# A change to a kernel

A Trainium2 kernel in Tile for eight cores. Each change is traced through the code before it is run; then its result is given, and at the end why.

## The inputs

From the reference program:

~~~python
D_MODEL = 1024
BATCH = 1
SEQ = 256
DEPTH = 1
DN_HEADS = 4
DN_HEAD_DIM = 128
DN_WIDTH = DN_HEADS * DN_HEAD_DIM
DN_CONV = 4
DN_CHUNK = 64
MB_HEADS = 8
MB_HEAD_DIM = 64
MB_WIDTH = MB_HEADS * MB_HEAD_DIM
MB_BLOCK = 256
MB_TOPK = 3
MB_QCHUNK = 32
N_BRANCH = 2
IN_COLS = 4 * DN_WIDTH + 2 * DN_HEADS + 4 * MB_WIDTH + N_BRANCH * D_MODEL
NORM_EPS = 1e-6
kernel_name = 'hybrid_deltanet_moba_gated_block'
_drawn_inputs = setup_float32
def setup_float32(seed: int = 0) -> dict:
    key = jax.random.key(0)
    ks = jax.random.split(key, 16)
    nrm = jax.random.normal
    d = D_MODEL
    dt = jnp.exp(jax.random.uniform(ks[9], (DEPTH, DN_HEADS), minval=np.log(1e-3), maxval=np.log(1e-1)))
    return {
        'x': nrm(ks[0], (BATCH, SEQ, d), jnp.float32),
        'c': nrm(ks[1], (BATCH, d), jnp.float32),
        'w_ada': nrm(ks[2], (DEPTH, d, 3 * d), jnp.float32) * (0.5 * d ** -0.5),
        'b_ada': nrm(ks[3], (DEPTH, 3 * d), jnp.float32) * 0.1,
        'g_pre': 1.0 + 0.02 * nrm(ks[4], (DEPTH, d), jnp.float32),
        'g_post': 1.0 + 0.02 * nrm(ks[5], (DEPTH, d), jnp.float32),
        'w_in': nrm(ks[6], (DEPTH, d, IN_COLS), jnp.float32) * d ** -0.5,
        'conv_w': nrm(ks[7], (DEPTH, DN_CONV, 3 * DN_WIDTH), jnp.float32) * DN_CONV ** -0.5,
        'a_log': jnp.log(jax.random.uniform(ks[8], (DEPTH, DN_HEADS), minval=1.0, maxval=16.0)),
        'dt_bias': dt + jnp.log(-jnp.expm1(-dt)),
        'dn_norm_g': 1.0 + 0.02 * nrm(ks[10], (DEPTH, DN_HEAD_DIM), jnp.float32),
        'w_proj_dn': nrm(ks[11], (DEPTH, DN_WIDTH, d), jnp.float32) * DN_WIDTH ** -0.5,
        'w_proj_mb': nrm(ks[12], (DEPTH, MB_WIDTH, d), jnp.float32) * MB_WIDTH ** -0.5,
        'w_out': nrm(ks[13], (DEPTH, d, d), jnp.float32) * d ** -0.5,
    }
def setup_float32(seed=0):
    import zlib
    import numpy as np
    out = dict(_drawn_inputs(seed))
    spreads = {}
    factors = {'g_pre': 5.577, 'g_post': 60.422, 'dn_norm_g': 27.069}
    for name, (base, spread) in spreads.items():
        noise = np.random.default_rng([zlib.crc32(name.encode()), seed]).standard_normal(out[name].shape)
        drawn = base * np.exp(spread * noise) if base else spread * noise
        out[name] = jnp.asarray(drawn.astype(out[name].dtype))
    for name, factor in factors.items():
        out[name] = (out[name] * factor).astype(out[name].dtype)
    return out
def setup_inputs():
    return {k: jnp.asarray(v).astype(jnp.bfloat16) for k, v in setup_float32(0).items()}
~~~

## The kernel

This version passes the check below.

~~~python
import math
import numpy as np
import ml_dtypes
from concourse import mybir
import concourse.bass as bass
ALL8 = ("core_a", "core_b", "hbm")
AF = mybir.ActivationFunctionType
OP = mybir.AluOpType
AX = mybir.AxisListType
ET = mybir.EngineType
BF = mybir.dt.bfloat16
F16 = mybir.dt.float16
F32 = mybir.dt.float32
EPS = 1e-6
NEG = -1e30
def input_shard_spec():
    return {"w_ada": (None, ALL8, None), "c": (None, ALL8)}
def _const_pack():
    p = np.arange(128)
    P, F = p[:, None], p[None, :]
    ident = np.eye(128)
    mi = np.where(P > F, NEG, 0.0)
    m16s = ((P // 16) == (F // 16)) & (F > P)
    moff = (P // 16) < (F // 16)
    blk = (P % 32) == (F % 32)
    sel = np.zeros((128, 2, 128))
    for b in range(2):
        for j in range(4):
            sel[2 * j + b, b, 32 * j:32 * j + 32] = 1.0
    return (np.concatenate([ident, mi, m16s, moff], axis=1).astype(ml_dtypes.bfloat16),
            np.concatenate([ident, sel.reshape(128, 256), blk], axis=1).astype(np.float32))
def _core_pack():
    t = np.zeros((8, 2, 8), np.float32)
    for c in range(8):
        for tap in range(4):
            for b in range(2):
                row = b * 4 + tap
                ident_blk = (c % 2 == 1) and b == 0
                t[c, 0, row] = 0.0 if ident_blk else 1.0
                t[c, 1, row] = (1.0 if tap == 3 else 0.0) if ident_blk else 0.0
    return t.reshape(8, 16)
def kernel(tc, ins, outs):
    nc = tc.nc
    pk, pf = _const_pack()
    cpk = nc.inline_tensor(pk, name="cpk")
    cpf = nc.inline_tensor(pf, name="cpf")
    cpc = nc.inline_tensor(_core_pack(), name="cpc")
    with tc.sbuf_pool(name="sb", bufs=1) as sb, tc.psum_pool(name="ps", bufs=1) as pp, \
            tc.manual_schedule(engines={ET.PE, ET.Activation, ET.DVE, ET.SP}):
        _body(tc, nc, ins, outs, cpk, cpf, cpc, sb, pp)
def _body(tc, nc, ins, outs, cpk, cpf, cpc, sb, pp):
    G = [list(range(8))]
    out = outs[0]
    V, A, PE, PL, SP = nc.vector, nc.scalar, nc.tensor, nc.gpsimd, nc.sync
    def ps(bank, shape, dt=F32):
        return pp.tile(shape, dt, name=f"ps{bank}", tag=f"ps{bank}")
    def T(shape, dt, name):
        return sb.tile(shape, dt, name=name)
    def mm(o, l, r, start=True, stop=True, **kw):
        PE.matmul(o, lhsT=l, rhs=r, start=start, stop=stop, **kw)
    def ts(o, i, s1, s2=None, op0=OP.mult, op1=None, eng=None):
        kw = {} if op1 is None else {"op1": op1}
        (eng or V).tensor_scalar(out=o, in0=i, scalar1=s1, scalar2=s2, op0=op0, **kw)
    def tt(o, a, b, op, eng=None):
        return (eng or V).tensor_tensor(out=o, in0=a, in1=b, op=op)
    stt = V.scalar_tensor_tensor
    act = A.activation
    def bcast(dst, src, stream, rearrange=None, repeat=None, **kx):
        with tc.collective(replica_groups=G, shared_outs=[dst], sems=1, stream=stream) as cc:
            kw = {"rearrange": rearrange} if rearrange else {"repeat": repeat}
            inc = cc.remote_dma_broadcast_einops(dst, src, remote_sem=cc.sems[0], **kw, **kx)
            cc.wait_inc(cc.sems[0], inc, acquire=[dst])
            return cc
    win = ins["w_in"][0]
    wz = T([128, 512], BF, "wz")
    V.memset(wz[:], 0.0)
    xt = T([128, 2, 1024], BF, "xt")
    A.preload_act_table_set("natural_log_exp_and_others")
    for t in range(2):
        SP.dma_start(out=xt[:, t, :], in_=ins["x"][0, 128 * t:128 * t + 128, :])
    cf = T([128, 512], F32, "cf")
    cb = T([128, 512], BF, "cb")
    A.dma_start(out=cb[:, 0:256], in_=cpk[:, 0:256])
    cc_ = T([128, 1], BF, "cc_")
    A.dma_start(out=cc_[:], in_=ins["c"][0].rearrange("(p o) -> p o", o=1))
    vr = T([128, 128], BF, "vr")
    A.dma_start(out=vr[0:24, :], in_=ins["b_ada"][0].rearrange("(k p) -> k p", p=128))
    wada = T([128, 3072], BF, "wada")
    SP.dma_start(out=wada[:, 0:2048], in_=ins["w_ada"][0, :, 0:2048])
    ald = T([128, 2, 4], BF, "ald")
    A.dma_start(out=ald[:, 0, :], in_=ins["a_log"][0:1, :].to_broadcast([128, 4]))
    psp = SP.partition_id()
    SP.dma_start(out=vr[24:32, :], in_=ins["g_pre"][0].rearrange("(k p) -> k p", p=128))
    wabs = T([128, 8], BF, "wabs")
    SP.dma_start(out=wabs[:], in_=win[bass.ds(psp * 128, 128), 2048:2056])
    wdn = T([128, 8, 2, 128], BF, "wdn")
    hsp = (psp // 2) * 128
    off1 = (psp % 2) * 512 + hsp + 512
    off = ((psp % 2) * 1536 + hsp, off1)
    cwr = T([128, 8], BF, "cwr")
    cpt = T([128, 16], F32, "cpt")
    def ldn(b, lo, hi):
        return SP.dma_start(out=wdn[:, lo:hi, b, :],
                            in_=win[128 * lo:128 * hi, bass.ds(off[b], 128)].rearrange("(k p) c -> p k c", p=128))
    ldn(1, 0, 4)
    ldn(1, 4, 8)
    for b in (1, 0):
        SP.dma_start(out=cwr[:, 4 * b:4 * b + 4],
                     in_=ins["conv_w"][0][:, bass.ds((hsp, off1)[b], 128)].rearrange("t p -> p t"))
    SP.dma_start(out=ald[:, 1, :], in_=ins["dt_bias"][0:1, :].to_broadcast([128, 4]))
    SP.dma_start(out=cpt[:], in_=cpc[bass.ds(psp, 1), :].to_broadcast([128, 16]))
    ldn(0, 0, 8)
    wmb = T([128, 8, 256], BF, "wmb")
    wmg = T([128, 8, 2, 128], BF, "wmg")
    wpm = T([64, 8, 128], BF, "wpm")
    wpd = T([128, 4, 128], BF, "wpd")
    xo = T([128, 256], BF, "xo")
    wo = T([128, 8, 1024], BF, "wo")
    def after(ld, cc):
        tc.add_manual_dep(ld.ins, (cc.last_trigger if hasattr(cc, "last_trigger") else cc).ins.name,
                          mybir.DependencyInfo(mybir.DependencyClass.Sync, mybir.DependencyReason.DATA))
    ident, mi, m16s_b, moff_b = (cb[:, 128 * i:128 * i + 128] for i in range(4))
    identf, selff, blkf = cf[:, 0:128], cf[0:8, 128:384], cf[:, 384:512]
    onesb = T([128, 128], BF, "onesb")
    V.memset(onesb[:], 1.0)
    meanb = T([128, 128], BF, "meanb")
    V.memset(meanb[:], 1.0 / 128)
    c1 = 128.0 * EPS
    c1h = float(np.float32(np.asarray(c1, ml_dtypes.bfloat16)))
    epsr = T([128, 2, 128], BF, "epsr")
    V.memset(epsr[:, 0, :], c1h)
    V.memset(epsr[:, 1, :], c1 - c1h)
    epst = T([128, 1], F32, "epst")
    V.memset(epst[:], EPS)
    epso = T([128, 1], F32, "epso")
    V.memset(epso[:], EPS + 128.0 * EPS * EPS)
    xp = T([128, 2, 259], BF, "xp")
    V.memset(xp[:, :, 0:3], 0.0)
    pte = PE.partition_id()
    pve = V.partition_id()
    hv = pve // 2
    ppl = PL.partition_id()
    hp = ppl // 2
    pdum = ps(7, [128, 512])
    def dummy(n, w=512):
        for _ in range(n):
            mm(pdum[:, 0:w], wz[:, 0:128], wz[:, 0:w])
    dummy(7)
    xsq = T([128, 2, 1024], BF, "xsq")
    xsa = T([128, 2], F32, "xsa")
    xsd = T([128, 2], F32, "xsd")
    xss = T([128, 2], F32, "xss")
    for t in range(2):
        act(xsq[:, t, 0:512], xt[:, t, 0:512], AF.Square, accum_out=xsa[:, t:t + 1])
        stt(xsq[:, t, 512:1024], xt[:, t, 512:1024], 1.0, xt[:, t, 512:1024], OP.mult, OP.mult,
            accum_out=xsd[:, t:t + 1])
    tt(xss[:], xsa[:], xsd[:], OP.add)
    ec = T([128, 1], F32, "ec")
    lc = T([128, 1], F32, "lc")
    sc_ = T([128, 1], F32, "sc_")
    cs = T([128, 1], BF, "cs")
    xln = T([128, 2], F32, "xln")
    xr_ = T([128, 2], F32, "xr_")
    act(ec[:], cc_[:], AF.Exp, scale=-1.0)
    act(lc[:], ec[:], AF.Ln, bias=1.0)
    act(xln[:], xss[:], AF.Ln, bias=epst[:], scale=1.0 / 1024)
    act(sc_[:], lc[:], AF.Exp, scale=-1.0)
    act(xr_[:], xln[:], AF.Exp, scale=-0.5)
    act(cs[:], cc_[:], AF.Copy, scale=sc_[:, 0:1])
    A.dma_start(out=cb[:, 256:512], in_=cpk[:, 256:512])
    dgr = T([128, 2, 128], BF, "dgr")
    for t in range(2):
        ts(dgr[:, t, :], ident, xr_[:, t:t + 1])
    ident16 = T([128, 128], F16, "ident16")
    PL.tensor_copy(ident16[:], ident)
    trif = T([128, 128], F32, "trif")
    ts(trif[:], mi, -1.0, op0=OP.is_gt, eng=PL)
    ntri = T([128, 128], F32, "ntri")
    ts(ntri[:], mi, -1.0, -1.0, OP.is_gt, OP.mult, eng=PL)
    suf = T([128, 128], F32, "suf")
    ts(suf[:], mi, -1.0, op0=OP.is_lt, eng=PL)
    wabx = T([128, 8, 8], BF, "wabx")
    bcast(wabx[:], wabs[:], "wab", repeat="R p f -> S p R f")
    pa = ps(6, [128, 16])
    xnT = T([128, 8, 256], BF, "xnT")
    def ada(lo, hi):
        for b in range(lo, hi):
            mm(pa[:, b:b + 1], wada[:, 128 * b:128 * b + 128], cs[:])
    def xtr(k2):
        px = ps(k2, [128, 2, 256])
        for kk in range(2):
            for t in range(2):
                k = 2 * k2 + kk
                mm(px[:, kk, 128 * t:128 * t + 128], xt[:, t, 128 * k:128 * k + 128], dgr[:, t, :])
        if k2 % 2 == 0:
            A.copy(xnT[:, 2 * k2:2 * k2 + 2, :], px[:])
        else:
            V.tensor_copy(xnT[:, 2 * k2:2 * k2 + 2, :], px[:])
    ada(0, 16)
    mine = T([128, 16], F32, "mine")
    V.tensor_copy(mine[:], pa[:])
    every = T([128, 9, 16], F32, "every")
    cce0 = bcast(every[:, 0:8, :], mine[:], "e0", repeat="R p f -> S p R f")
    SP.dma_start(out=wmb[:], in_=win[:, bass.ds(psp * 256 + 2056, 256)].rearrange("(k p) c -> p k c", p=128))
    SP.dma_start(out=cf[:], in_=cpf[:, :])
    SP.dma_start(out=wada[:, 2048:3072], in_=ins["w_ada"][0, :, 2048:3072])
    SP.dma_start(out=vr[32:40, :], in_=ins["g_post"][0].rearrange("(k p) -> k p", p=128))
    SP.dma_start(out=vr[40:41, :], in_=ins["dn_norm_g"][0:1, :])
    for b in (1, 0):
        for h in range(2):
            SP.dma_start(out=wmg[:, 4 * h:4 * h + 4, b, :],
                         in_=win[512 * h:512 * h + 512, bass.ds(psp * 128 + 4104 + 1024 * b, 128)].rearrange(
                             "(k p) c -> p k c", p=128))
    pvr = ps(4, [128, 48], BF)
    PE.transpose(pvr[:, 0:32], vr[0:32, :], ident[0:32, 0:32])
    vec = T([128, 40], F32, "vec")
    V.tensor_copy(vec[:, 0:32], pvr[:, 0:32])
    V.tensor_copy(every[:, 8, 0:8], vec[:, 0:8])
    ts(every[:, 8, 8:16], vec[:, 8:16], 1.0, op0=OP.add)
    for k2 in range(3):
        xtr(k2)
    px3 = [ps(3, [128, 256]), ps(5, [128, 256])]
    for kk in range(2):
        for t in range(2):
            mm(px3[kk][:, 128 * t:128 * t + 128], xt[:, t, 128 * (6 + kk):128 * (7 + kk)], dgr[:, t, :])
    for kk in range(2):
        A.copy(xnT[:, 6 + kk, :], px3[kk][:])
    dummy(2)
    dummy(1)
    cwc = T([128, 8], F32, "cwc")
    dg = T([128, 8, 128], BF, "dg")
    al1 = T([128, 4], F32, "al1")
    wown = T([128, 8, 2], BF, "wown")
    ts(wown[:, :, 0:1], wabx[:, :, bass.ds(hv, 1)], -1.0)
    V.tensor_copy(wown[:, :, 1:2], wabx[:, :, bass.ds(hv + 4, 1)])
    V.tensor_copy(al1[:, 0:1], ald[:, 0, bass.ds(hv, 1)])
    mod = T([128, 16], F32, "mod")
    V.tensor_reduce(mod[:], every[:].rearrange("p r f -> p f r"), axis=AX.X, op=OP.add)
    Asc = T([128, 8], F32, "Asc")
    tt(Asc[:], mod[:, 8:16], vec[:, 24:32], OP.mult)
    hT = T([128, 8, 256], BF, "hT")
    for k in (1, 4, 7):
        act(hT[:, k, :], xnT[:, k, :], AF.Identity, scale=Asc[:, k:k + 1], bias=mod[:, k:k + 1])
    ea = T([128, 1], F32, "ea")
    nea = T([128, 1], F32, "nea")
    wsc = T([128, 8, 2], BF, "wsc")
    modb = T([128, 8], BF, "modb")
    for k in (0, 2, 3, 5, 6):
        ts(hT[:, k, :], xnT[:, k, :], Asc[:, k:k + 1], mod[:, k:k + 1], OP.mult, OP.add)
        if k == 0:
            tt(wsc[:], wown[:], Asc[:].unsqueeze(2).to_broadcast([128, 8, 2]), OP.mult)
            V.tensor_copy(modb[:], mod[:, 0:8])
        if k == 2:
            tt(cwc[:], cwr[:], cpt[:, 0:8], OP.mult)
            tt(cwc[:], cwc[:], cpt[:, 8:16], OP.add)
            for b in (1, 0):
                tt(dg[:, 4 * b:4 * b + 4, :], ident.unsqueeze(1).to_broadcast([128, 4, 128]),
                   cwc[:, 4 * b:4 * b + 4].unsqueeze(2).to_broadcast([128, 4, 128]), OP.mult, eng=PL)
    for t in range(2):
        V.tensor_copy(al1[:, 2 + t:3 + t], ald[:, 1, bass.ds(hv, 1)])
    pdn = [ps(1, [128, 256]), ps(0, [128, 256])]
    pab = ps(6, [128, 2, 2])
    ordk = (0, 1, 2, 3, 4, 5, 6, 7)
    def proj(b, k):
        mm(pdn[b][:], wdn[:, k, b, :], hT[:, k, :], start=(k == ordk[0]), stop=(k == ordk[-1]))
    def pabx(lo, hi):
        for k in range(lo, hi):
            for t in range(2):
                mm(pab[:, t, :], xnT[:, k, 128 * t:128 * t + 128], wsc[:, k, :], start=False, stop=False)
    proj(1, 0)
    mm(pab[:].rearrange("p t x -> p (t x)"), wz[:, 0:128], wz[:, 0:4], stop=False)
    pabx(0, 4)
    for k in (1, 2):
        proj(1, k)
    pabx(4, 6)
    for k in (3, 4, 5):
        proj(1, k)
    pabx(6, 8)
    for k in (6, 7):
        proj(1, k)
    for k in range(8):
        mm(pab[:], modb[:, k:k + 1].to_broadcast([128, 128]), wown[:, k, :].unsqueeze(1).to_broadcast([128, 2, 2]),
           start=False, stop=(k == 7))
    act(ea[:], al1[:, 0:1], AF.Exp)
    xa = T([128, 2], F32, "xa")
    tt(xa[:], pab[:, :, 1], al1[:, 2:4], OP.add)
    bl = T([128, 2], F32, "bl")
    ts(bl[:], pab[:, :, 0], 80.0, op0=OP.min)
    xab = T([128, 2], F32, "xab")
    stt(xab[:], xa[:], -1.0, xa[:], OP.mult, OP.max)
    ts(nea[:], ea[:], -1.0)
    xe = T([128, 2], F32, "xe")
    A.copy(xp[:, 1, 3:259], pdn[1][:])
    act(xe[:], xab[:], AF.Exp, scale=-1.0)
    xl = T([128, 2], F32, "xl")
    act(xl[:], xe[:], AF.Ln, bias=1.0)
    spl = T([128, 2], F32, "spl")
    stt(spl[:], xa[:], 0.0, xl[:], OP.max, OP.add)
    gm = T([128, 2], F32, "gm")
    ts(gm[:], spl[:], nea[:, 0:1])
    eb = T([128, 2], F32, "eb")
    eb1 = T([128, 2], F32, "eb1")
    act(eb[:], bl[:], AF.Exp)
    pmb = [None, None]
    def mbproj(b, lo, hi):
        if lo == 0:
            pmb[b] = ps(2 + b, [128, 256])
        for k in range(lo, hi):
            mm(pmb[b][:], wmb[:, k, 128 * b:128 * b + 128], hT[:, k, :], start=(k == 0), stop=(k == 7))
    pcv = [None, None]
    def conv(b):
        pcv[b] = ps(4 if b else 6, [128, 256])
        for tap in range(4):
            mm(pcv[b][:], dg[:, 4 * b + tap, :], xp[:, b, tap:tap + 256], start=(tap == 0), stop=(tap == 3))
    pC = ps(0, [128, 4])
    pR0 = ps(5, [128, 128])
    pR1 = ps(6, [128, 2, 128])
    conv(1)
    for k in range(4):
        proj(0, k)
    mm(pC[:, 0:2], ntri[:], gm[:])
    mm(pC[:, 2:3], suf[:], gm[:, 0:1])
    mm(pR0[:], gm[:, 0:1].to_broadcast([128, 128]), trif[:], stop=False)
    mm(pR0[:], ident, mi, start=False)
    mm(pR1[:, 1, :], gm[:, 1:2].to_broadcast([128, 128]), trif[:], stop=False)
    mm(pR1[:, 1, :], ident, mi, start=False)
    mm(pR1[:, 0, :], gm[:, 1:2].to_broadcast([128, 128]), trif[:])
    y = T([128, 2, 256], BF, "y")
    se = [T([128, 256], F32, f"se{b}") for b in range(2)]
    sl = [T([128, 256], F32, f"sl{b}") for b in range(2)]
    sg = [T([128, 256], F32, f"sg{b}") for b in range(2)]
    E0 = T([128, 256], F16, "E0")
    E1 = T([128, 128], F16, "E1")
    bcol = T([128, 3], F32, "bcol")
    mbs = T([64, 8, 256], BF, "mbs")
    EY = T([128, 2, 128], F16, "EY")
    EN = T([128, 2, 128], F16, "EN")
    ts(eb1[:], eb[:], 1.0, op0=OP.add)
    V.tensor_copy(bcol[:], pC[:, 0:3])
    act(se[1][:], pcv[1][:], AF.Exp, scale=-1.0)
    act(sl[1][:], se[1][:], AF.Ln, bias=1.0)
    act(sg[1][:], sl[1][:], AF.Exp, scale=-1.0)
    act(E0[:, 0:128], pR0[:], AF.Exp, bias=bcol[:, 0:1])
    act(E1[:], pR1[:, 1, :], AF.Exp, bias=bcol[:, 1:2])
    act(E0[:, 128:256], pR1[:, 0, :], AF.Exp, bias=bcol[:, 2:3])
    sqk = T([128, 256], BF, "sqk")
    y1i = tt(y[:, 1, :], pcv[1][:], sg[1][:], OP.mult)
    vx = T([128, 8 * 256], BF, "vx")
    ccvx = bcast(vx[:].rearrange("p (r f) -> p r f", r=8), y[:, 1, :], "vx", repeat="R p f -> S p R f")
    ld = SP.dma_start(out=wpm[:], in_=ins["w_proj_mb"][0][:, bass.ds(psp * 128, 128)].rearrange("(k p) c -> p k c", p=64))
    after(ld, y1i)
    SP.dma_start(out=wpd[:], in_=ins["w_proj_dn"][0][:, bass.ds(psp * 128, 128)].rearrange("(k p) c -> p k c", p=128))
    for j in range(4):
        SP.dma_start(out=xo[32 * j:32 * j + 32, :], in_=ins["x"][0, bass.ds(psp * 32, 32), 256 * j:256 * j + 256])
    tt(sqk[:], y[:, 1, :], y[:, 1, :], OP.mult)
    tt(EN[:, 0, :], E0[:, 0:128], moff_b, OP.mult, eng=PL)
    tt(EN[:, 1, :], E1[:], moff_b, OP.mult, eng=PL)
    pss = ps(0, [128, 2])
    pKk = ps(7, [128, 384])
    mm(pKk[:, 0:256], y[:, 1, 0:128], y[:, 1, :])
    mm(pKk[:, 256:384], y[:, 1, 128:256], y[:, 1, 128:256])
    for t in range(2):
        mm(pss[:, t:t + 1], sqk[:, 128 * t:128 * t + 128], onesb[:, 0:1])
    for k in range(4, 8):
        proj(0, k)
    mbproj(0, 0, 8)
    mbproj(1, 0, 4)
    for t in range(2):
        tt(EY[:, t, :], (E0[:, 0:128], E1[:])[t], m16s_b, OP.mult)
    den = T([128, 2], F32, "den")
    stt(den[:], pss[:], EPS, eb1[:], OP.add, OP.mult)
    sj = T([128, 2], F32, "sj")
    V.reciprocal(sj[:], den[:])
    Y = T([128, 2, 128], F16, "Y")
    NT = T([128, 2, 128], F16, "NT")
    dblk = (pKk[:, 0:128], pKk[:, 256:384])
    for t in range(2):
        stt(Y[:, t, :], dblk[t], sj[:, t:t + 1], EY[:, t, :], OP.mult, OP.mult)
    V.tensor_copy(xp[:, 0, 3:259], pdn[0][:])
    A.copy(mbs[:, 0, :], pmb[0][0:64, :])
    A.copy(mbs[:, 1, :], pmb[0][64:128, :])
    PL.tensor_copy(mbs[:, 4:6, :], mbs[:, 0:2, :])
    mbx = T([64, 8 * 256], BF, "mbx")
    zx = T([128, 8 * 256], BF, "zx")
    pfil = [None]
    def fil(n):
        for _ in range(n):
            mm(pfil[0][:], wz[:, 0:128], wz[:, 0:256])
    def pair(name):
        return T([128, 2, 128], F16, name)
    def pp2(bank, dt=F32):
        return ps(bank, [128, 2, 128], dt)
    def mm2(p, l, r, start=True, stop=True):
        for t in range(2):
            mm(p[:, t, :], l[:, t, :], r[:, t, :], start=start, stop=stop)
    pmg = {}
    gtl = {}
    def merge(b, lo, hi):
        if lo == 0:
            pmg[b] = ps(mgbank[b], [128, 256])
        for k in range(lo, hi):
            mm(pmg[b][:], wmg[:, k, b, :], hT[:, k, :], start=(k == 0), stop=(k == 7))
    mgbank = {1: 3, 0: 1}
    mgbank[0] = 6
    N = pair("N")
    A21 = T([128, 128], F16, "A21")
    Q0 = T([128, 256], F16, "Q0")
    Q1 = T([128, 128], F16, "Q1")
    pX = pp2(4, F16)
    for t in range(2):
        PE.transpose(pX[:, t, :], Y[:, t, :], ident16[:])
    mbproj(1, 4, 8)
    pag = ps(6, [128, 8])
    for b in range(8):
        mm(pag[:, b:b + 1], wada[:, 2048 + 128 * b:2048 + 128 * b + 128], cs[:])
    mine2 = T([128, 8], F32, "mine2")
    every2 = T([128, 8, 8], F32, "every2")
    X = pair("X")
    A.copy(X[:], pX[:])
    A.copy(mbs[:, 2, :], pmb[1][0:64, :])
    A.copy(mbs[:, 3, :], pmb[1][64:128, :])
    PL.tensor_copy(mbs[:, 6:8, :], mbs[:, 2:4, :])
    ccmb = bcast(mbx[:].rearrange("p (r f) -> p r f", r=8), mbs[:], "mb", rearrange="R p S f -> S p R f")
    Gt = pair("Gt0")
    tt(Gt[:], ident16[:].unsqueeze(1).to_broadcast([128, 2, 128]), Y[:], OP.subtract)
    A.copy(mine2[:], pag[:])
    bcast(every2[:], mine2[:], "e1", repeat="R p f -> S p R f")
    pa1, pa2 = pp2(5), pp2(1)
    mm2(pa1, Y, X)
    mm2(pa2, X, Y)
    X2, Y2 = pair("X2"), pair("Y2")
    A.copy(X2[:], pa1[:])
    V.tensor_copy(Y2[:], pa2[:])
    merge(1, 0, 2)
    stt(NT[:, 0, :], dblk[0], sj[:, 0:1], EN[:, 0, :], OP.mult, OP.mult)
    lnk = T([128, 2], F32, "lnk")
    act(lnk[:], pss[:], AF.Ln, bias=epst[:])
    pG = pp2(5)
    mm2(pG, X2, Gt)
    pa1, pa2 = pp2(4), pp2(1)
    mm2(pa1, Y2, X2)
    mm2(pa2, X2, Y2)
    X4, Y4, Gt1 = pair("X4"), pair("Y4"), pair("Gt1")
    tt(Gt1[:], pG[:], Gt[:], OP.add)
    x4i = A.copy(X4[:], pa1[:])
    V.tensor_copy(Y4[:], pa2[:])
    stt(NT[:, 1, :], dblk[1], sj[:, 1:2], EN[:, 1, :], OP.mult, OP.mult)
    vsc = T([128, 2], F32, "vsc")
    act(vsc[:], lnk[:], AF.Exp, scale=0.5)
    conv(0)
    pG = pp2(5)
    mm2(pG, X4, Gt1)
    pa1 = pp2(4)
    mm2(pa1, Y4, X4)
    pN = pp2(2, F16)
    for t in range(2):
        PE.transpose(pN[:, t, :], NT[:, t, :], ident16[:])
    X8, Gt2 = pair("X8"), pair("Gt2")
    tt(Gt2[:], pG[:], Gt1[:], OP.add)
    A.copy(X8[:], pa1[:])
    A.copy(N[:], pN[:])
    act(se[0][:], pcv[0][:], AF.Exp, scale=-1.0)
    stt(A21[:], pKk[:, 128:256], sj[:, 0:1], E0[:, 128:256], OP.mult, OP.mult)
    act(sl[0][:], se[0][:], AF.Ln, bias=1.0)
    merge(1, 2, 4)
    pG = pp2(5)
    mm2(pG, X8, Gt2)
    Gt3 = pair("Gt3")
    tt(Gt3[:], pG[:], Gt2[:], OP.add)
    ot = ((pte // 2) * 2 + 1) * 256
    otv = ((ppl // 2) * 2 + 1) * 256
    pV = pp2(2)
    for t in range(2):
        mm(pV[:, t, :], vx[:, bass.ds(ot + 128 * t, 128)], ident)
    Vb = T([128, 2, 128], BF, "Vb")
    act(sg[0][:], sl[0][:], AF.Exp, scale=-1.0)
    for t in range(2):
        act(Vb[:, t, :], pV[:, t, :], AF.Copy, scale=vsc[:, t:t + 1])
    mo = (pte // 4) * 256
    pS = ps(0, [128, 384])
    mm(pS[:, 0:128], mbx[:, bass.ds(mo, 128)], mbx[:, bass.ds(mo + 512, 128)], stop=False)
    mm(pS[:, 0:128], mi, ident, start=False)
    mm(pS[:, 128:384], mbx[:, bass.ds(mo + 128, 128)], mbx[:, bass.ds(mo + 512, 256)], stop=False)
    mm(pS[:, 256:384], mi, ident, start=False)
    mx = T([128, 2], F32, "mx")
    nmx = T([128, 2], F32, "nmx")
    V.tensor_reduce(mx[:, 0:1], pS[:, 0:128], axis=AX.X, op=OP.max)
    mzs = T([64, 256], BF, "mzs")
    PL.tensor_copy(mzs[:], mbx[:, bass.ds((ppl // 4) * 256 + 6 * 256, 256)])
    me, ml, ms2 = T([64, 256], F32, "me"), T([64, 256], F32, "ml"), T([64, 256], F32, "ms2")
    pF, pFt, pZ = pp2(4), pp2(1), pp2(5)
    mm2(pFt, N, Gt3)
    mm2(pF, Gt3, N)
    mm(pZ[:, 1, :], Gt3[:, 1, :], ident16[:])
    mm(pZ[:, 0, :], Gt3[:, 0, :], Vb[:, 0, :])
    pvn = ps(2, [128, 2, 64])
    for t in range(2):
        mm(pvn[:, t, :], mbx[:, bass.ds(mo + 4 * 256 + 128 * t, 128)], ident[0:64, 0:64])
    merge(1, 4, 5)
    F1, Ft1 = pair("F1"), pair("Ft1")
    ZK = T([128, 2, 128], BF, "ZK0")
    V.tensor_copy(Ft1[:], pFt[:])
    A.copy(F1[:], pF[:])
    V.tensor_copy(ZK[:], pZ[:])
    y0i = tt(y[:, 0, :], pcv[0][:], sg[0][:], OP.mult)
    cczx = bcast(zx[:].rearrange("p (r f) -> p r f", r=8), y[:, 0, :], "zx", repeat="R p f -> S p R f")
    def ldo(h, dep=None):
        ld = SP.dma_start(out=wo[:, h, :], in_=ins["w_out"][0, 128 * h:128 * h + 128, :])
        if dep is not None:
            after(ld, dep)
    ldo(0, x4i)
    ldo(1)
    ldo(2)
    ldo(3, y0i)
    for h in range(4, 8):
        ldo(h)
    V.tensor_reduce(mx[:, 1:2], pS[:, 128:384], axis=AX.X, op=OP.max)
    ts(nmx[:], mx[:], -0.125)
    P = T([128, 3, 128], BF, "P")
    sm = T([128, 2], F32, "sm")
    rs = T([128, 2], F32, "rs")
    vn = T([128, 2, 64], BF, "vn")
    A.copy(vn[:], pvn[:])
    act(me[:], mzs[:], AF.Exp, scale=-1.0)
    act(ml[:], me[:], AF.Ln, bias=1.0)
    pZ, pF, pFt = pp2(5), pp2(4), pp2(1)
    mm2(pFt, F1, Ft1)
    mm2(pF, Ft1, F1)
    mm2(pZ, Ft1, ZK)
    pKq = ps(7, [128, 384])
    mm(pKq[:, 0:256], y[:, 1, 0:128], y[:, 0, :])
    mm(pKq[:, 256:384], y[:, 1, 128:256], y[:, 0, 128:256])
    pgv = ps(2, [128, 16], BF)
    PE.transpose(pgv[:, 0:9], vr[32:41, :], ident[32:41, 32:41])
    merge(1, 5, 6)
    F2, Ft2 = pair("F2"), pair("Ft2")
    ZK1 = T([128, 2, 128], BF, "ZK1")
    V.tensor_copy(Ft2[:], pFt[:])
    A.copy(F2[:], pF[:])
    tt(ZK1[:], ZK[:], pZ[:], OP.subtract)
    gv = T([128, 16], F32, "gv")
    A.copy(gv[:, 0:9], pgv[:, 0:9])
    act(P[:, 0, :], pS[:, 0:128], AF.Exp, bias=nmx[:, 0:1], scale=0.125, accum_out=sm[:, 0:1])
    pZ, pFt = pp2(5), pp2(1)
    mm2(pFt, F2, Ft2)
    mm2(pZ, Ft2, ZK1)
    merge(1, 6, 8)
    merge(0, 0, 2)
    Ft4 = pair("Ft4")
    ZK2 = T([128, 2, 128], BF, "ZK2")
    A.copy(Ft4[:], pFt[:])
    tt(ZK2[:], ZK1[:], pZ[:], OP.add)
    act(P[:, 1:3, :].rearrange("p a f -> p (a f)"), pS[:, 128:384], AF.Exp, bias=nmx[:, 1:2], scale=0.125,
        accum_out=sm[:, 1:2])
    stt(Q0[:], pKq[:, 0:256], sj[:, 0:1], E0[:], OP.mult, OP.mult)
    V.reciprocal(rs[:], sm[:])
    ts(P[:, 0, :], P[:, 0, :], rs[:, 0:1])
    ts(P[:, 1:3, :], P[:, 1:3, :], rs[:, 1:2])
    act(ms2[:], ml[:], AF.Exp, scale=-1.0)
    msz = T([64, 256], F32, "msz")
    tt(msz[:], ms2[:], mzs[:], OP.mult, eng=PL)
    zz = T([128, 256], F32, "zz")
    ts(zz[:], zx[:, bass.ds(otv, 256)], gv[:, 8:9], eng=PL)
    sqq = T([128, 256], BF, "sqq")
    act(sqq[:], y[:, 0, :], AF.Square)
    pZ = pp2(5)
    mm2(pZ, Ft4, ZK2)
    ZK3 = T([128, 2, 128], BF, "ZK3")
    tt(ZK3[:], ZK2[:], pZ[:], OP.add)
    stt(Q1[:], pKq[:, 256:384], sj[:, 1:2], E1[:], OP.mult, OP.mult)
    pPT = ps(2, [128, 3, 128], BF)
    for i in range(3):
        PE.transpose(pPT[:, i, :], P[:, i, :], ident)
    merge(0, 2, 5)
    pM = [ps(0, [128, 128]), ps(5, [128, 128])]
    for i in range(2):
        mm(pM[0][:], epsr[:, i, :], sqq[:, 0:128], start=(i == 0), stop=False)
    pR2, pP = ps(4, [128, 128]), ps(7, [128, 128])
    mm(pR2[:], A21[:], ZK3[:, 0, :])
    mm(pP[:], ZK3[:, 1, :], Q1[:])
    pO = [ps(1, [128, 128]), ps(3, [128, 128])]
    mm(pO[0][:], ZK3[:, 0, :], Q0[:, 0:128])
    mm(pO[1][:], ZK3[:, 0, :], Q0[:, 128:256], stop=False)
    R2 = T([128, 128], BF, "R2")
    P22 = T([128, 128], BF, "P22")
    osq, poz, oln, orr, od, odx = [], [], [], [], [], []
    for t in range(2):
        osq.append(T([128, 128], BF, f"osq{t}"))
        poz.append(T([128, 128], F32, f"poz{t}"))
        oln.append(T([128, 128], F32, f"oln{t}"))
        orr.append(T([128, 128], F32, f"orr{t}"))
        od.append(T([128, 128], BF, f"od{t}"))
        odx.append(T([128, 8, 128], BF, f"odx{t}"))
    ge = {b: T([128, 256], F32, f"ge{b}") for b in range(2)}
    gl = {b: T([128, 256], F32, f"gl{b}") for b in range(2)}
    gates = {b: T([128, 256], F32, f"gg{b}") for b in range(2)}
    act(ge[1][:], pmg[1][:], AF.Exp, scale=-1.0)
    A.copy(P22[:], pP[:])
    tt(R2[:], Vb[:, 1, :], pR2[:], OP.subtract)
    act(osq[0][:], pO[0][:], AF.Square)
    PT = T([128, 384], BF, "PT")
    V.tensor_copy(PT[:], pPT[:].rearrange("p a b -> p (a b)"))
    mm(pO[1][:], R2[:], P22[:], start=False)
    mm(pM[0][:], meanb[:], osq[0][:], start=False)
    for i in range(2):
        mm(pM[1][:], epsr[:, i, :], sqq[:, 128:256], start=(i == 0), stop=False)
    tt(poz[0][:], pO[0][:], zz[:, 0:128], OP.mult)
    act(osq[1][:], pO[1][:], AF.Square)
    pOm = ps(4, [64, 256])
    mm(pOm[:], vn[:, 0, :], PT[:, 0:256], stop=False)
    mm(pOm[:, 128:256], vn[:, 1, :], PT[:, 256:384], start=False)
    mm(pM[1][:], meanb[:], osq[1][:], start=False)
    merge(0, 5, 8)
    om = T([64, 256], BF, "om")
    omx = T([64, 8, 256], BF, "omx")
    tt(om[:], pOm[:], msz[:], OP.mult)
    bcast(omx[:], om[:], "om", repeat="R p f -> S p R f")
    for t in range(2):
        act(oln[t][:], pM[t][:], AF.Ln, bias=epso[:])
        act(orr[t][:], oln[t][:], AF.Exp, scale=-0.5)
        if t == 1:
            tt(poz[1][:], pO[1][:], zz[:, 128:256], OP.mult)
        odi = tt(od[t][:], poz[t][:], orr[t][:], OP.mult)
        bcast(odx[t][:], od[t][:], f"od{t}", repeat="R p f -> S p R f")
    red2 = T([128, 8], F32, "red2")
    gtf = T([128, 8], F32, "gtf")
    gpc = T([128, 8], F32, "gpc")
    gpT = T([8, 128], F32, "gpT")
    GP = T([128, 256], F32, "GP")
    V.tensor_reduce(red2[:], every2[:].rearrange("p r f -> p f r"), axis=AX.X, op=OP.add)
    tt(gtf[:], red2[:], vec[:, 16:24], OP.add)
    tt(gpc[:], gv[:, 0:8], gtf[:], OP.mult)
    pgt = ps(2, [8, 128])
    pd0 = ps(0, [128, 512])
    def tdum(n):
        for _ in range(n):
            mm(pd0[:], wz[:, 0:128], wz[:])
    tdum(4)
    act(gl[1][:], ge[1][:], AF.Ln, bias=1.0)
    act(ge[0][:], pmg[0][:], AF.Exp, scale=-1.0)
    act(gates[1][:], gl[1][:], AF.Exp, scale=-1.0)
    act(gl[0][:], ge[0][:], AF.Ln, bias=1.0)
    act(gates[0][:], gl[0][:], AF.Exp, scale=-1.0)
    gdn, gmb = gates[0], gates[1]
    sl_ = (slice(0, 128), slice(128, 256))
    t1 = T([128, 256], BF, "t1")
    t2 = T([128, 256], BF, "t2")
    mmx = T([128, 8, 32], BF, "mmx")
    pYm = ps(4, [128, 256])
    for k in range(8):
        mm(pYm[:], wpm[:, k, :], omx[:, k, :], start=(k == 0), stop=(k == 7))
    tt(t1[:], pYm[:], gmb[:], OP.mult)
    pYd = [ps(1, [128, 128]), ps(7, [128, 128])]
    for t in range(2):
        for h in range(4):
            mm(pYd[t][:], wpd[:, h, :], odx[t][:, 2 * h, :], start=(h == 0), stop=(h == 3))
        tt(t2[:, sl_[t]], pYd[t][:], gdn[:, sl_[t]], OP.mult)
    for t in range(2):
        tt(mmx[:].rearrange("p s r -> p (s r)")[:, sl_[t]], t1[:, sl_[t]], t2[:, sl_[t]], OP.add)
    mxr = T([128, 8, 32], BF, "mxr")
    bcast(mxr[:], mmx[:], "mx", rearrange="R p S r -> S p R r")
    PE.transpose(pgt[:], gpc[:], identf)
    V.tensor_copy(gpT[:], pgt[:])
    pGP = ps(2, [128, 2, 128])
    for b in range(2):
        mm(pGP[:, b, :], selff[:, 128 * b:128 * b + 128], gpT[:])
    A.copy(GP[:], pGP[:].rearrange("p b f -> p (b f)"))
    tdum(2)
    pWo = ps(3, [128, 256])
    for k in range(8):
        for j2 in range(4):
            mm(pWo[32 * j2:32 * j2 + 32, :], mxr[:, k, :], wo[:, k, 256 * j2:256 * j2 + 256],
               start=(k == 0), stop=(k == 7), tile_position=(0, 32 * j2))
    fsq = T([128, 256], BF, "fsq")
    fss = T([128, 1], F32, "fss")
    act(fsq[:], pWo[:], AF.Square, accum_out=fss[:])
    pfs = ps(5, [128, 1])
    mm(pfs[:], blkf, fss[:])
    fln = T([128, 1], F32, "fln")
    act(fln[:], pfs[:], AF.Ln, bias=epst[:], scale=1.0 / 1024)
    fr = T([128, 1], F32, "fr")
    act(fr[:], fln[:], AF.Exp, scale=-0.5)
    gf = T([128, 256], F32, "gf")
    tt(gf[:], pWo[:], GP[:], OP.mult)
    fo = T([128, 256], BF, "fo")
    stt(fo[:], gf[:], fr[:], xo[:], OP.mult, OP.add)
    fin = T([32, 8, 4, 256], BF, "fin")
    bcast(fin[:], fo[:], "fo", repeat="R (j r) f -> S r R j f", sizes={"j": 4})
    SP.dma_start(out=out[0].rearrange("(s r) f -> r s f", s=8), in_=fin[:].rearrange("r s j f -> r s (j f)"))
~~~

## The check

Each version is built for the chip and then run in the instruction-level simulator with its race detector on. The run must end, and the outputs must be finite and agree with the reference within bounds. A version can fail by a data race, a semaphore race, a deadlock, NaN or inf, wrong values, a read of memory that it has not written, or a refusal by the build. The simulator fills memory that was never written with NaN and refuses most reads of bytes that still belong to an earlier tile. Tile gives a tile its slot at its first write; tiles of one tag take their slots in the order in which the code first writes them, while other ready work may be reordered; a deadlock over slots is found when the kernel is built. The race detector takes semaphore waits and drains, with what follows from them, as order. Queue order serves between TensorE's matmuls and transposes, except in the row-tile case below; on another engine it does not order a compute instruction's write after an earlier compute instruction's read, whatever the distance. It also counts as data races, when nothing orders them, two engines on one PSUM bank and 32-partition quadrant, reads included; two matmuls from different row tiles of one tiling mode into one bank and quadrant; and two Pool instructions in which different Q7 cores both read or both write the same 16 partitions, the cores being counted from each operand's start partition. A wait on an engine's compute instruction covers its earlier compute instructions. Most reads of SBUF or PSUM bytes last written under another tensor's name are refused, padding included.

## Change 1, to the kernel above

~~~diff
--- before.py
+++ after.py
@@ -167,7 +167,6 @@
     act(sc_[:], lc[:], AF.Exp, scale=-1.0)
     act(xr_[:], xln[:], AF.Exp, scale=-0.5)
     act(cs[:], cc_[:], AF.Copy, scale=sc_[:, 0:1])
-    A.dma_start(out=cb[:, 256:512], in_=cpk[:, 256:512])
     dgr = T([128, 2, 128], BF, "dgr")
     for t in range(2):
         ts(dgr[:, t, :], ident, xr_[:, t:t + 1])
@@ -201,6 +200,7 @@
     V.tensor_copy(mine[:], pa[:])
     every = T([128, 9, 16], F32, "every")
     cce0 = bcast(every[:, 0:8, :], mine[:], "e0", repeat="R p f -> S p R f")
+    SP.dma_start(out=cb[:, 256:512], in_=cpk[:, 256:512])
     SP.dma_start(out=wmb[:], in_=win[:, bass.ds(psp * 256 + 2056, 256)].rearrange("(k p) c -> p k c", p=128))
     SP.dma_start(out=cf[:], in_=cpf[:, :])
     SP.dma_start(out=wada[:, 2048:3072], in_=ins["w_ada"][0, :, 2048:3072])
@@ -273,6 +273,7 @@
     for k in (1, 2):
         proj(1, k)
     pabx(4, 6)
+    dummy(1)
     for k in (3, 4, 5):
         proj(1, k)
     pabx(6, 8)
@@ -281,6 +282,7 @@
     for k in range(8):
         mm(pab[:], modb[:, k:k + 1].to_broadcast([128, 128]), wown[:, k, :].unsqueeze(1).to_broadcast([128, 2, 2]),
            start=False, stop=(k == 7))
+    dummy(1)
     act(ea[:], al1[:, 0:1], AF.Exp)
     xa = T([128, 2], F32, "xa")
     tt(xa[:], pab[:, :, 1], al1[:, 2:4], OP.add)
@@ -314,7 +316,8 @@
             mm(pcv[b][:], dg[:, 4 * b + tap, :], xp[:, b, tap:tap + 256], start=(tap == 0), stop=(tap == 3))
     pC = ps(0, [128, 4])
     pR0 = ps(5, [128, 128])
-    pR1 = ps(6, [128, 2, 128])
+    pR1 = ps(6, [128, 128])
+    pR1b = ps(3, [128, 128])
     conv(1)
     for k in range(4):
         proj(0, k)
@@ -322,9 +325,8 @@
     mm(pC[:, 2:3], suf[:], gm[:, 0:1])
     mm(pR0[:], gm[:, 0:1].to_broadcast([128, 128]), trif[:], stop=False)
     mm(pR0[:], ident, mi, start=False)
-    mm(pR1[:, 1, :], gm[:, 1:2].to_broadcast([128, 128]), trif[:], stop=False)
-    mm(pR1[:, 1, :], ident, mi, start=False)
-    mm(pR1[:, 0, :], gm[:, 1:2].to_broadcast([128, 128]), trif[:])
+    mm(pR1[:], gm[:, 1:2].to_broadcast([128, 128]), trif[:], stop=False)
+    mm(pR1[:], ident, mi, start=False)
     y = T([128, 2, 256], BF, "y")
     se = [T([128, 256], F32, f"se{b}") for b in range(2)]
     sl = [T([128, 256], F32, f"sl{b}") for b in range(2)]
@@ -341,8 +343,8 @@
     act(sl[1][:], se[1][:], AF.Ln, bias=1.0)
     act(sg[1][:], sl[1][:], AF.Exp, scale=-1.0)
     act(E0[:, 0:128], pR0[:], AF.Exp, bias=bcol[:, 0:1])
-    act(E1[:], pR1[:, 1, :], AF.Exp, bias=bcol[:, 1:2])
-    act(E0[:, 128:256], pR1[:, 0, :], AF.Exp, bias=bcol[:, 2:3])
+    act(E1[:], pR1[:], AF.Exp, bias=bcol[:, 1:2])
+    act(E0[:, 128:256], pR1b[:], AF.Exp, bias=bcol[:, 2:3])
     sqk = T([128, 256], BF, "sqk")
     y1i = tt(y[:, 1, :], pcv[1][:], sg[1][:], OP.mult)
     vx = T([128, 8 * 256], BF, "vx")
@@ -361,6 +363,7 @@
     mm(pKk[:, 256:384], y[:, 1, 128:256], y[:, 1, 128:256])
     for t in range(2):
         mm(pss[:, t:t + 1], sqk[:, 128 * t:128 * t + 128], onesb[:, 0:1])
+    mm(pR1b[:], gm[:, 1:2].to_broadcast([128, 128]), trif[:])
     for k in range(4, 8):
         proj(0, k)
     mbproj(0, 0, 8)
~~~

### Trace

1. Hunks in the diff's order.
 - Hunks 1 and 2: the load of `cb[:, 256:512]` leaves the Activation queue and goes to the SP queue, after the `e0` broadcast and before the `wmb` load.
 - Hunks 3 and 4: one `dummy(1)` after `pabx(4, 6)` and one after the `modb` matmuls. Each is a 512-column matmul into `pdum`, tag `ps7`.
 - Hunk 5: `pR1` shrinks from `[128, 2, 128]` to `[128, 128]` in `ps6`. A new tile `pR1b`, `[128, 128]`, takes tag `ps3`.
 - Hunk 6: the two matmuls of the old `pR1[:, 1, :]` now go to `pR1[:]`. The matmul of the old `pR1[:, 0, :]` is removed here.
 - Hunk 7: the exponentials into `E1` and `E0[:, 128:256]` read `pR1[:]` and `pR1b[:]`.
 - Hunk 8: `mm(pR1b[:], gm[:, 1:2].to_broadcast([128, 128]), trif[:])` is added after the `pss` matmuls.

2. Moved constant load. Who reads columns 256 to 511 of `cb`? They are `m16s_b` and `moff_b`. The first readers are `tt(EN[:, 0, :], E0[:, 0:128], moff_b, OP.mult, eng=PL)` and later the `EY` products. `ident` and `mi` are columns 0 to 255, still loaded by `A.dma_start(out=cb[:, 0:256], ...)`. In the code the new load stands long before the `EN` line, so the read-after-write edge is recorded and Tile emits the wait. The target is SBUF, a plain bf16 copy with no cast, legal from SP. No earlier line writes or reads those columns. The order is closed by the `EN` line standing below the load.

3. SP queue neighbours. Could the load be held behind something that needs `EN`? Before it on SP stand the early weight loads; after it come `wmb`, `cf`, `wada`, `vr` and `wmg`. None of those reads `EN` or `E0`. The load has no input from compute, so no cycle arises through it.

4. The dummies. `pdum = ps(7, [128, 512])` is one full 2 KiB bank. The next tile of tag `ps7` is `pKk`, first written by `mm(pKk[:, 0:256], y[:, 1, 0:128], y[:, 1, :])`. Are both new calls above that line? Yes: one lies in the projection block and one before `act(ea[:], ...)`, so `pdum` is still the holder of the slot. Both are TensorE writes in queue order from one full-array tile, and nothing reads `pdum`. Does the first one break the open group in `pab` or `pdn[1]`? Those are banks 6 and 0, since `pdn = [ps(1, ...), ps(0, ...)]`; the Trainium skill's page on PSUM limits a `first_mm` clear to the output's own bank. The groups stay intact.

5. The shrunken `pR1`. Bank 6 held `pab`, read by `tt(xa[:], pab[:, :, 1], ...)` and `ts(bl[:], pab[:, :, 0], ...)`; both are coded before the first write of `pR1`. The group is `stop=False`, then `start=False`, on 128 fp32 columns: 512 bytes of the bank. `act(E1[:], pR1[:], AF.Exp, bias=bcol[:, 1:2])` follows in the code and sees the finished sum. The values equal the old `pR1[:, 1, :]`. Bank 6's next tile is `pag`, written later. This part holds.

6. Bank 3 by its sequence of tiles. Its holder before is `px3[0] = ps(3, [128, 256])`, written by two matmuls and read by `A.copy(xnT[:, 6 + kk, :], px3[kk][:])`. Then comes `pR1b`, whose only write is the line of hunk 8. Then `pmb[1] = ps(2 + 1, ...)`, first written in `mbproj(1, 0, 4)`, which stands below hunk 8. So by first writes the order is `px3[0]`, `pR1b`, `pmb[1]`, and that sequence is in itself sound.

7. Where does the read of `pR1b` stand against its write? The read is `act(E0[:, 128:256], pR1b[:], AF.Exp, bias=bcol[:, 2:3])`. After it in the code come the `sqk` tile, `y1i = tt(y[:, 1, :], ...)`, the `vx` broadcast, the `wpm`, `wpd` and `xo` loads, the two `EN` products, the two `pKk` matmuls, and the two `pss` matmuls. Only then comes `mm(pR1b[:], ...)`. The read is traced before the only write. The old code had `mm(pR1[:, 0, :], ...)` above the exponential; hunk 6 removed it and nothing replaced it above the read.

8. Could Tile turn the pair round? Dependencies follow the order in which instructions are traced: a read followed by a write is write-after-read, so the matmul is made to wait for the exponential, not the reverse. The schedule is also manual for Activation and PE. The hardware view agrees: nothing makes the Activation instruction wait for a later matmul. So the exponential takes bank 3 bytes that no instruction has written as `pR1b`; if an address is given at all, the last writer of those bytes was `px3[0]`. Most reads under another tensor's name are refused, and never-written PSUM is NaN. Either way the first event is an unwritten read.

9. Might it appear as a hang instead? A tile gets its slot at its first write. If the read had to hold until `pR1b` owns a slot while the matmul waits on the read, the two would block each other. The data path itself holds no such cycle: the matmul needs `pKk`'s `y[:, 1, :]`, which needs `sg[1]`, and that precedes the `E0` exponentials on Activation. Whether the builder refuses a read of a tile without a slot is not shown by the printed lines.

10. Consequences of the early read, briefly. `E0[:, 128:256]` feeds `A21` and `Q0`, thus `pR2` and `pO[1]`, so a run that let the read pass would be wrong in the output too. `E0[:, 0:128]` and `E1` are correct. The late write into `pR1b` has no reader at all.

11. Weighing. The moved load, the dummies and the split of `pR1` hold. The certain fault is that `act(E0[:, 128:256], pR1b[:], ...)` precedes `mm(pR1b[:], ...)` in the code, on every schedule. The forecast is a refused read of memory that its own tile has not written; a build-time deadlock over the slot or a refusal by the builder is the lesser possibility.

Verdict before the run: it reads memory that it has not written, or goes out of bounds (chance of passing: 3 in 100).

### Result

The version read memory that it had not written, or went out of bounds.

~~~text
concourse.bass_interp.WorkerFailure: Worker process crashed during simulation: 1 (exit code 1), 2 (exit code 1), 3 (exit code 1), 4 (exit code 1), 5 (exit code 1), 6 (exit code 1), 7 (exit code 1), 8 (exit code 1)
Worker 1 raised RuntimeError: Attempt to read data for psum tensor ps3_369 (id: 15) accessed memory that's potentially conflicting with
- ps3_265 (line 56, id: 7)
(The other workers' errors are in this exception's `raised`, and on stderr.)
~~~

## Trying a fix

Steps 7 and 8 found it. The message names `ps3_369`, likely `pR1b`, as the tile read, and `ps3_265`, likely `px3[0]`, as the bytes' earlier owner. The read must follow its matmul; lowering the exponential keeps the matmul deferred.

~~~diff
--- before.py
+++ after.py
@@ -345,5 +345,4 @@
     act(E0[:, 0:128], pR0[:], AF.Exp, bias=bcol[:, 0:1])
     act(E1[:], pR1[:], AF.Exp, bias=bcol[:, 1:2])
-    act(E0[:, 128:256], pR1b[:], AF.Exp, bias=bcol[:, 2:3])
     sqk = T([128, 256], BF, "sqk")
     y1i = tt(y[:, 1, :], pcv[1][:], sg[1][:], OP.mult)
@@ -365,4 +364,5 @@
         mm(pss[:, t:t + 1], sqk[:, 128 * t:128 * t + 128], onesb[:, 0:1])
     mm(pR1b[:], gm[:, 1:2].to_broadcast([128, 128]), trif[:])
+    act(E0[:, 128:256], pR1b[:], AF.Exp, bias=bcol[:, 2:3])
     for k in range(4, 8):
         proj(0, k)
~~~

The matmul now precedes its only reader, so the exponential waits for it, and `pmb[1]` takes bank 3 after that read. `A21` and `Q0` still read `E0[:, 128:256]` later. The new wait of Activation on TensorE closes no cycle, because `pKk` and `pss` need only `sg[1]`, already issued, and DVE work. The `EN` and `EY` products read other columns. A fault hidden behind the first is the small remaining risk. Chance of passing: 92 in 100.

The patched version passed the check.

The run confirms the order of matmul, exponential and then `pmb[1]` in bank 3, though not on a chip. The patch cures the fault and keeps the deferred matmul. The exponential now waits for the matmul, which stands behind those of `pKk` and `pss` in the TensorE queue. Putting the matmul back above the old exponential would also serve, but would undo the deferral.

## Why change 1 failed

The deciding rule is the check's: most reads of bytes last written under another tensor's name are refused, and so was this one. Dependencies follow the order of the code, so a read above its write gets no wait. Before the change `mm(pR1[:, 0, :], ...)` stood above the exponential and protected it.

A chip would be harmed (not run): the exponential takes whatever bank 3 holds, likely the old activations of `px3[0]`, and the output would be wrong.

The trace in hindsight. Step 7 decided it: it set the read of `pR1b` against its only write and found the write later in the code. Step 6 had already named `px3[0]` as the earlier holder of bank 3.

Step 9 words one ground wrongly: the `pR1b` matmul does not itself need `y[:, 1, :]`, since its operands are `gm[:, 1:2]` and `trif[:]`, and it is the TensorE queue that puts it behind the `pKk` matmuls. Step 8 left open "Either way" between NaN and another tensor's name; the result settles it as the conflict with an earlier tile. Step 9's doubt over a deadlock or a builder refusal is settled too: the program was built and stopped in simulation. The moved `cb` load, the dummies and the split of `pR1`, which steps 2 to 5 found sound, stand unchanged in the patched version, which passed.

To carry over. When a matmul into a new PSUM tile is moved down the code, check that every reader of that tile still stands below it; on a reused tag with `bufs=1` the reader can meet the previous tile's bytes.
